# A change to a kernel

A Trainium2 kernel in raw Bass. Each change is traced through the code before it is run; then its result is given, and at the end why.

## The inputs

From the reference program:

~~~python
D_MODEL = 2048
BATCH = 1
SEQ = 512
DEPTH = 1
CHUNK = 64
D_RWKV = D_MODEL // 2
D_HGRN = D_MODEL - D_RWKV
RWKV_HEAD = 64
RWKV_HEADS = D_RWKV // RWKV_HEAD
DECAY_RANK = max(32, int(round(1.8 * D_RWKV ** 0.5 / 32)) * 32)
A_RANK = max(32, int(round(1.8 * D_RWKV ** 0.5 / 32)) * 32)
VRES_RANK = max(32, int(round(1.3 * D_RWKV ** 0.5 / 32)) * 32)
HGRN_EXPAND = 128
HGRN_HEADS = D_HGRN // HGRN_EXPAND
HGRN_HEAD_V = D_HGRN // HGRN_HEADS
RWKV_COLS = 4 * D_RWKV + DECAY_RANK + A_RANK
HGRN_COLS = 4 * D_HGRN
IN_COLS = RWKV_COLS + HGRN_COLS
ALPHA = (2 * DEPTH) ** 0.25
BETA = (8 * DEPTH) ** -0.25
LN_EPS = 1e-5
GN_EPS = 64e-5
RMS_EPS = 1e-5
LB_FLOOR = 1e-30
DEPTH_2 = 2
Q_BLOCK = 128
N_MIXERS = 2
EPS = 1e-6
A_HEADS = 16
A_NOPE = 128
A_ROPE = 64
A_QK = A_NOPE + A_ROPE
A_V = 128
A_Q_LORA = 512
A_KV_LORA = 512
A_WIDTH = A_HEADS * A_V
A_IN = A_Q_LORA + A_KV_LORA + A_ROPE + A_WIDTH
ROPE_THETA = 10000.0
B_HEADS = 8
B_HD = 128
B_V = 2 * B_HD
def setup_inputs(seed=0):
    out = dict(first_inputs(seed))
    for name, value in second_inputs(seed + 1).items():
        if name != "x":
            out[name + "_2"] = value
    return out
def setup_inputs(seed=0):
    import zlib
    import numpy as np
    out = dict(_drawn_inputs(seed))
    spreads = {}
    factors = {'w_decay_up': 8.0,
     'a0': 5.928,
     'k_k': 8.0,
     'k_a': 5.586,
     'ln_x_w': 5.898,
     'ln_x_b': 8.0,
     'g_norm_w': 4.612,
     'a_norm_2': 8.0,
     'a_q_norm_2': 8.0,
     'a_kv_norm_2': 8.0,
     'a_q_gain_2': 8.0,
     'a_k_gain_2': 8.0,
     'b_norm_2': 3.537,
     'b_q_gain_2': 6.818,
     'b_k_gain_2': 6.805,
     'b_lambda_q2_2': 11.087,
     'b_subln_2': 62.168,
     'b_lambda_k1_2': 4.473}
    for name, (base, spread) in spreads.items():
        noise = np.random.default_rng([zlib.crc32(name.encode()), seed]).standard_normal(out[name].shape)
        drawn = base * np.exp(spread * noise) if base else spread * noise
        out[name] = __import__('jax').numpy.asarray(drawn.astype(out[name].dtype))
    for name, factor in factors.items():
        out[name] = (out[name] * factor).astype(out[name].dtype)
    return out
~~~

## The kernel

This version passes the check below. Parts that the changes do not touch are left out, as marked.

~~~python
from contextlib import ExitStack
import numpy as np
import concourse.bass as bass
from concourse import mybir
ACT = mybir.ActivationFunctionType
ALU = mybir.AluOpType
AX = mybir.AxisListType
F32 = mybir.dt.float32
F32R = mybir.dt.float32r
I32 = mybir.dt.int32
P = 128
SEQ = 512
D_MODEL = 2048
KB = D_MODEL // P
TB = SEQ // P
D_RWKV = D_HGRN = D_MODEL // 2
CHUNK = 64
NC_R = SEQ // CHUNK
PAIRS = D_RWKV // P
# ... lines 20 to 37 left out
SLOTS = 4
UNIT_KB = 8
PIECES = 4
# ... lines 41 to 45 left out
U_GATE = U_OUT1 + 2 * KB
U_KPE = U_GATE + 2 * A_HEADS
U_LAT = U_KPE + 2
U_MLA = U_LAT + 16
# ... lines 50 to 66 left out
def constants():
# ... lines 68 to 86 left out
    rwkv.append(np.tile(np.arange(SEQ) % CHUNK != 0, (P, 1)))
# ... lines 88 to 94 left out
    hgrn.append(np.tile(np.arange(SEQ) % P != 0, (P, 1)))
# ... lines 96 to 107 left out
class Steps:
    def __init__(self, sem, names):
        self.sem, self.order, self.at = sem, names.split(), 0
        self.n = len(self.order)
        assert len(set(self.order)) == self.n
    def done(self, name, turn=0):
        return turn * self.n + (self.order.index(name) + 2)
# ... lines 115 to 122 left out
    def after(self, turns=1):
# ... lines 124 to 128 left out
T_GATE = T_OUT1 + KB
T_KPE = T_GATE + A_HEADS
T_LAT = T_KPE + 1
T_MLA = T_LAT + 2 * LB
# ... lines 133 to 154 left out
def build(nc, io):
    stack = ExitStack()
    with stack:
        sem = lambda name: stack.enter_context(nc.semaphore(name))
        steps_of = {"pe": [], "act": [], "dve": []}
        def steps(name, names):
            steps_of[name.split("_")[-1]].append(sem(name))
            return Steps(steps_of[name.split("_")[-1]][-1], names)
# ... lines 163 to 165 left out
        proj = [stack.enter_context(nc.psum_tensor(f"proj{b}", [P, 512], F32)) for b in range(4)]
        works = stack.enter_context(nc.psum_tensor("work", [P, 4 * 512], F32))
        work = [works[:, 512 * b:512 * (b + 1)] for b in range(4)]
# ... lines 169 to 189 left out
        hi_v = w_hi[:, :].rearrange("p (s k c) -> p s k c", s=SLOTS, k=UNIT_KB)
        lo_v = w_lo[:, :].rearrange("p (s k c) -> p s k c", s=SLOTS, k=UNIT_KB)
        xh, xl = ([tokens(x_parts[b // UNIT_KB][part][:, :], SEQ)[:, b % UNIT_KB] for b in range(KB)]
                  for part in range(2))
        mix_v = tokens(mix[:, :], SEQ)
        def p1(name, n):
            return par1[:, bass.ds(R1[name][0] + n, 1)]
# ... lines 197 to 200 left out
        w_loaded = [sem(f"w_loaded{s}") for s in range(SLOTS)]
# ... lines 202 to 206 left out
        w_used = sem("w_used")
# ... lines 208 to 223 left out
        def load_unit(sp, unit, slot, parts):
            sp.wait_ge(w_used, unit + 1)
# ... lines 226 to 236 left out
        def split_weights(pool):
            def split(s, unit, turn, pieces=PIECES):
                pool.wait_ge(w_loaded[s], 32 * turn + 32)
                pool.sem_inc(pool_waited, 1)
                part = lambda v, slot, q: v[:, slot, PIECE_KB * q:PIECE_KB * (q + 1)]
                for q in range(pieces):
                    pool.tensor_scalar(part(hi_v, s, q), part(raw_v, s, q), 1.0, 1.0,
                                       ALU.mult, ALU.mult).then_inc(hi_done, 1)
                for q in range(pieces):
                    pool.wait_ge(hi_done, PIECES * unit + q + 1)
                    pool.tensor_tensor(part(lo_v, s, q), part(raw_v, s, q), part(hi_v, s, q).bitcast(F32),
                                       ALU.subtract).then_inc(w_split, 1)
                if pieces < PIECES:
                    pool.sem_inc(hi_done, PIECES - pieces)
                    pool.sem_inc(w_split, PIECES - pieces)
# ... lines 252 to 266 left out
        def project(pe, unit, tile, bank, slot=0):
            for h in range(2):
                pe.wait_ge(w_split, PIECES * (unit + h + 1))
# ... lines 270 to 272 left out
                for k in range(UNIT_KB):
# ... lines 274 to 276 left out
                    if k == UNIT_KB - 1:
                        mm.then_inc(w_used, 1)
                    yield
        def tile_done(eng, last_unit):
            eng.wait_ge(w_used, SLOTS + last_unit + 1)
        def run(gen, parts=None):
            if parts is None:
                for _ in gen:
                    pass
            else:
                for _ in range(parts):
                    next(gen, None)
# ... lines 289 to 294 left out
        a1 = Arena(nc, stage_start, nc.sbuf_usable_end)
# ... lines 296 to 298 left out
        a1.at = nc.sbuf_usable_end // 32 * 32 - 4 * (2 * P + 64)
# ... lines 300 to 339 left out
        def start_pe(pe):
            pe.sem_inc(w_used, SLOTS)
            pe.wait_ge(ident_loaded, 16)
            part = project(pe, U_LORA, T_LORA, 3)
            for n in range(KB):
# ... lines 345 to 347 left out
                if n >= 4:
                    pe.wait_ge(S1_DVE.sem, S1_DVE.done(f"lo{n - 4}"))
# ... lines 350 to 355 left out
            for g in (2, 3):
                pe.wait_ge(S1_DVE.sem, S1_DVE.done(f"lo{4 * g + 3}"))
# ... lines 358 to 367 left out
        def start_act(act):
            load_rows1(act)
            for n in range(KB):
                act.wait_ge(S1_PE.sem, S1_PE.done(f"x{n}"))
                act.activation(x_blocks(0, n), tokens(work[n % 4][:, :], P), ACT.Copy).then_inc(S1_ACT.mark(f"hi{n}"), 1)
            act.wait_ge(S1_PE.sem, S1_PE.done("par1"))
            act.activation(par1[:, 0:N1], work[0][:, 0:N1], ACT.Copy).then_inc(S1_ACT.mark("par1"), 1)
            act.wait_ge(S1_ACT.sem, S1_ACT.done("par1"))
            act.activation(half1[:, 0:N1], par1[:, 0:N1], ACT.Copy, scale=0.5).then_inc(S1_ACT.mark("half1"), 1)
# ... lines 377 to 382 left out
        def par2_act(act):
            act.wait_ge(par2_turned, 1)
            act.activation(par2[:, 0:N2], work[1][:, 0:N2], ACT.Copy).then_inc(par2_made, 1)
            act.wait_ge(consts_loaded, 16 * N_CONST_DMAS)
        def start_dve(dve):
            for n in range(KB):
                dve.wait_ge(S1_ACT.sem, S1_ACT.done(f"hi{n}"))
                dve.tensor_tensor(x_blocks(1, n), tokens(work[n % 4][:, :], P), x_blocks(0, n).bitcast(F32),
                                  ALU.subtract).then_inc(S1_DVE.mark(f"lo{n}"), 1)
# ... lines 392 to 413 left out
        RSQRT = "half_bits guess rx rh rw rv ry sx sh out_"
        def rsqrt_steps(dve, steps, turn, scratch, y, w, out, tag=""):
# ... lines 416 to 688 left out
        def rwkv_act(act):
            act.wait_ge(LORA_DVE.sem, LORA_DVE.done("zero_y"))
            tile_done(act, U_LORA + 1)
            act.activation(yt(0), proj[3][:, :], ACT.Copy).then_inc(tile_free, 1)
            act.wait_ge(LORA_DVE.sem, LORA_DVE.done("s"))
            act.activation(wa[0:RANK, :], wa[0:RANK, :], ACT.Tanh).then_inc(lora_tanh, 1)
            def take_tiles(p, tiles):
                for j in tiles:
                    tile_done(act, U_RWKV + 8 * p + 2 * j + 1)
                    act.activation(yt(j), proj[j][:, :], ACT.Copy).then_inc(tile_free, 1)
# ... lines 699 to 713 left out
        def rwkv_prep_act(act, p):
            need = lambda steps, name: act.wait_ge(steps.sem, steps.done(name, p))
            act.activation(lora_s[:, :], lora[:, bass.ds(p * P, P)], ACT.Copy).then_inc(PR_ACT.mark("lora"), 1)
# ... lines 717 to 723 left out
            act.activation(sq_k, sh[:, K_], ACT.Square, scale=p1("k_k", p)).then_inc(PR_ACT.mark("sq"), 1)
# ... lines 725 to 734 left out
            for h, hs in enumerate(HEADS):
                ins = act.activation(k_over[HEADS[1 - h], :], k_s[hs, :], ACT.Copy)
# ... lines 737 to 739 left out
            for h, hs in enumerate(HEADS):
                ins = act.activation(ar_over[HEADS[1 - h]], ar[hs], ACT.Copy)
            ins.then_inc(PR_ACT.mark("ar_over"), 1)
        def turn_heads(act, dst, bank, over=0):
            for q in range(2):
                for h in range(2):
                    ins = act.activation(dst.rearrange("p (b q d) -> p b q d", q=2, d=64)[HEADS[h], :, q],
                                         work[bank][:, :].rearrange("p (b h d) -> p b h d", h=2, d=64)[HEADS[q], :, h ^ over],
                                         ACT.Copy)
            return ins
        def rwkv_within_act(act, p):
            need = lambda steps, name: act.wait_ge(steps.sem, steps.done(name, p))
            def odd_blocks_over(m, ready):
                need(RW_DVE, ready)
                for h, hs in enumerate(HEADS):
                    _, odd = halves(tri_t[hs, 0:SEQ // 2], m)
                    ins = act.activation(tri_over[HEADS[1 - h], :].rearrange("p (x m) -> p x m", m=m), odd, ACT.Copy)
# ... lines 757 to 770 left out
        def rwkv_chunks_act(act, p, prep, take=lambda j: None, behind=lambda: None):
            need = lambda steps, name: act.wait_ge(steps.sem, steps.done(name, p))
            need(RW_PE, "As")
            act.activation(ask[:, 1:NC_R, 0:64], tokens(work[2][:, 64:512], 64), ACT.Copy).then_inc(RW_ACT.mark("As"), 1)
# ... lines 775 to 777 left out
            act.activation(answers[:, 64:512], work[1][:, 64:512], ACT.Copy).then_inc(RW_ACT.mark("W0"), 1)
            need(RW_PE, "W1")
            act.activation(answers[:, 512:1024], work[2][:, :], ACT.Copy).then_inc(RW_ACT.mark("W1"), 1)
# ... lines 781 to 785 left out
            act.activation(g_sq, g_cen, ACT.Square).then_inc(RW_ACT.mark("gsq"), 1)
# ... lines 787 to 791 left out
        def rwkv_dve(dve):
# ... lines 793 to 799 left out
            dve.scalar_tensor_tensor(wa[:, :], diff, p1("mu", 32), yt(0), ALU.mult, ALU.add)\
# ... lines 801 to 804 left out
            with dve.Fori(0, PAIRS - 1) as i:
                rwkv_within_dve(dve, i)
                rwkv_chunks_dve(dve, i, rwkv_prep_dve(dve, i + 1))
            rwkv_within_dve(dve, PAIRS - 1)
            rwkv_chunks_dve(dve, PAIRS - 1, iter(()))
            stage_left(dve, [(RW_DVE.sem, RW_DVE.after(PAIRS))])
        def shift(dve, p, j, steps, name):
# ... lines 812 to 816 left out
            dve.scalar_tensor_tensor(sh[:, j], diff, p1("mu", 8 * j + p), yt(j), ALU.mult, ALU.add)\
               .then_inc(steps.mark("s_" + name), 1)
        def rwkv_prep_dve(dve, p):
# ... lines 820 to 822 left out
            yield from shift(dve, p, R_, PR_DVE, "r")
            yield
            yield from shift(dve, p, K_, PR_DVE, "k")
# ... lines 826 to 845 left out
            yield from rsqrt_steps(dve, PR_DVE, p, work[1][:, 16:32], small[:, 16:24], small[:, 40:48], small[:, 8:16])
# ... lines 847 to 858 left out
            done(dve.scalar_tensor_tensor(kk, sh[:, K_], p1("k_k", p), work[1][:, :], ALU.mult, ALU.mult), "kkn")
# ... lines 860 to 870 left out
            done(dve.tensor_tensor(ar[:, :, 1, :], tokens(sh[:, R_], 64), tokens(e_inc, 64), ALU.mult), "R")
            yield
            yield from shift(dve, p, V_, PR_DVE, "v")
# ... lines 874 to 922 left out
        def rwkv_chunks_dve(dve, p, prep):
# ... lines 924 to 960 left out
            done(dve.scalar_tensor_tensor(g_out, g_out, h1("gn_w", p), bonus, ALU.mult, ALU.add), "o1")
# ... lines 962 to 964 left out
            done(dve.scalar_tensor_tensor(mix_v[:, bass.ds(p, 1), :].rearrange("p a t -> p (a t)"), g_out, h1("gn_b", p),
                                          gate, ALU.add, ALU.mult), "out")
        class OutStage:
            def __init__(self, tag, number, unit, tile, source, o_hi, o_lo):
                self.number, self.unit, self.tile = number, unit, tile
                self.source, self.o_hi, self.o_lo = source, o_hi, o_lo
                self.hi = steps(f"{tag}_hi_act", " ".join(f"hi{k}" for k in range(KB)))
                self.lo = steps(f"{tag}_lo_dve", " ".join(f"lo{k}" for k in range(KB)))
                self.sum = sem(f"{tag}_sum")
        def out_half(pe, st_, i, j, h, ks=range(UNIT_KB)):
            unit, tile = st_.unit + 8 * i + 4 * h + j, st_.tile + 4 * i + j
            pe.wait_ge(w_split, PIECES * (unit + 1))
            if h == 0:
                pe.wait_ge(tile_free, tile - 3)
            s = (st_.unit + j) % SLOTS
            for k in ks:
                b = h * UNIT_KB + k
                pe.wait_ge(st_.lo.sem, st_.lo.done(f"lo{b}"))
                mm = multiply(pe, proj[j % 4][:, :], hi_v[:, s, k], lo_v[:, s, k],
                              st_.o_hi[b], st_.o_lo[b], b == 0, b == KB - 1)
# ... lines 985 to 996 stand in the diff
            with sp.Fori(0, KB // 4) as i:
                for h in range(2):
                    for j in range(4):
                        slot = (st_.unit + j) % SLOTS
                        load_unit(sp, st_.unit + 8 * i + 4 * h + j, slot,
                                  [(raw_v[:, slot, 4 * q:4 * q + 4],
                                    w[k:k + 512, bass.ds((4 * i + j) * P, P)].rearrange("(k p) c -> p k c", p=P))
                                   for q, k in ((0, 1024 * h), (1, 1024 * h + 512))])
        def out_split_act(act, st_, blocks):
            for k in blocks:
                act.activation(st_.o_hi[k], st_.source[:, k], ACT.Copy).then_inc(st_.hi.mark(f"hi{k}"), 1)
        def out_split_dve(dve, st_, blocks):
            for k in blocks:
                dve.wait_ge(st_.hi.sem, st_.hi.done(f"hi{k}"))
                dve.tensor_tensor(st_.o_lo[k], st_.source[:, k], st_.o_hi[k].bitcast(F32),
                                  ALU.subtract).then_inc(st_.lo.mark(f"lo{k}"), 1)
        FIRST, LAST = range(UNIT_KB), range(UNIT_KB, KB)
        def flat(ap):
            return ap.rearrange("p a t -> p (a t)")
        o_hi4 = tokens(nc.alloc_sbuf_tensor_at("o_hi4", [P, KB * SEQ], F32R, offset=stage_start)[:, :], SEQ)
        o_lo4 = tokens(nc.alloc_sbuf_tensor_at("o_lo4", [P, KB * SEQ], F32R, offset=o_start)[:, :], SEQ)
        OUT1 = OutStage("out1", 4, U_OUT1, T_OUT1, mix_v, *([v[:, b] for b in range(KB)] for v in (o_hi4, o_lo4)))
# ... lines 1019 to 1032 stand in the diff
        assert a3.at == OUT1.o_hi_at + 4 * UNIT_KB * SEQ
        hy = a3.take("hy", 4 * SEQ)
        hyt = tokens(hy[:, :], SEQ)
        ht = [None] * 10
        for n in (0, 1, 3, 2, 4, 5, 6, 7, 8, 9):
            ht[n] = a3.take(f"hg_tmp{n}", SEQ)
        c_hgrn = a3.take("c_hgrn", CH_END)
        sig = a3.take("sig", 2 * SEQ)
        AHEAD1 = ((8, 12), (12, 15))
# ... lines 1042 to 1059 left out
        def hgrn_project(pe, h):
            for j in range(4):
                yield from project(pe, U_HGRN + 8 * h + 2 * j, T_HGRN + 4 * h + j, j, U_HGRN + 2 * j)
        def hgrn_pe(pe):
            part = hgrn_project(pe, 1)
            for parts in hgrn_mix_pe(pe, 0, 14):
                run(part, 2 * parts)
            run(part)
            with pe.Fori(2, H_HEADS) as i:
                part = hgrn_project(pe, i)
# ... lines 1070 to 1076 stand in the diff
            stage_end(pe, 3, [(HG_PE.sem, HG_PE.after(H_HEADS))])
        def hgrn_mix_pe(pe, h, before=12):
            need = lambda steps, name: pe.wait_ge(steps.sem, steps.done(name, h))
            yield 2
            pe.wait_ge(HG_DVE.sem, HG_DVE.after(h))
            pe.wait_ge(tile_free, T_HGRN + 4 * h + HI + 1)
            for name, src, bank in (("it", hyt[:, HI], 1), ("kd", ht[9][:, :], 2)):
                if name == "kd":
                    yield before - 2
                    need(HG_DVE, "kd")
                for c in range(TB):
                    mm = pe.transpose(work[bank][:, c * P:(c + 1) * P], src[:, c * P:(c + 1) * P], ident)
                mm.then_inc(HG_PE.mark(name), 1)
            for c in range(TB):
                cs = slice(c * P, (c + 1) * P)
                mm = pe.matmul(work[3][:, cs], ht[2][:, cs], sig[:, cs], start=True, stop=True)
            mm.then_inc(HG_PE.mark("diag"), 1)
            for n, m in enumerate(H_LEVELS):
                yield 2
                need(HG_DVE, f"K{m}")
                if n == 0:
                    need(HG_ACT, "kd")
# ... lines 1099 to 1105 left out
                mm.then_inc(HG_PE.mark(f"L{m}"), 1)
# ... lines 1107 to 1109 left out
            mm.then_inc(HG_PE.mark("KV"), 1)
            yield 2
            need(HG_DVE, "a1")
            for c in range(TB):
# ... lines 1114 to 1118 left out
                pe.matmul(work[0][:, cs], i_t[:, cs], att[:, cs], start=(c == 0), stop=True)\
                  .then_inc(HG_PE.mark(f"O{c}"), 1)
            yield 1
            need(HG_ACT, "osq")
            for b in range(TB):
                mm = pe.matmul(work[2][:, b:b + 1], ht[8][:, b * P:(b + 1) * P], ones[:, 0:1], start=True, stop=True)
            mm.then_inc(HG_PE.mark("ss"), 1)
# ... lines 1126 to 1129 left out
            mm.then_inc(HG_PE.mark("inv"), 1)
        def hgrn_take_tiles(act, h):
            for j in range(4):
                tile_done(act, U_HGRN + 8 * h + 2 * j + 1)
                if j == HI:
                    for q, out in enumerate(straight_and_back(hyt[:, j])):
                        ins = act.activation(out, in_pairs(proj[j][:, :])[:, :, q], ACT.Copy)
                else:
                    ins = act.activation(hyt[:, j], proj[j][:, :], ACT.Copy)
# ... lines 1139 to 1143 left out
        def hgrn_act(act):
# ... lines 1145 to 1147 left out
            OUT1.hi.marked_in_loop(UNIT_KB)
            hgrn_mix_act(act, H_HEADS - 1, lambda n: out_split_act(act, OUT1, range(*AHEAD1[n])))
            stage_end(act, 3, [(HG_ACT.sem, HG_ACT.after(H_HEADS))])
        def hgrn_mix_act(act, h, split=lambda n: None):
            need = lambda steps, name: act.wait_ge(steps.sem, steps.done(name, h))
            chain = lambda: act.wait_ge(HG_ACT.sem, HG_ACT.so_far(h))
            step = lambda name, out, in_, func, **kw: act.activation(out, in_, func, **kw)\
                .then_inc(HG_ACT.mark(name), 1)
            t = [x[:, :] for x in ht]
            lb_col = lambda n: lbs[:, bass.ds(8 * n + h, 1)]
            act.wait_ge(tile_free, T_HGRN + 4 * h + HF + 1)
            step("af", t[0], hyt[:, HF], ACT.Abs)
            chain()
            step("ef", t[0], t[0], ACT.Exp, scale=-1.0)
            chain()
            step("lf", t[0], t[0], ACT.Ln, bias=1.0)
            act.activation(flat(o_hi4[:, bass.ds(h, 1), :]), flat(mix_v[:, bass.ds(h, 1), :]), ACT.Copy)\
               .then_inc(OUT1.hi.sem, 1)
            need(HG_DVE, "ls")
            step("dd", t[3], t[1], ACT.Abs, bias=lb_col(2))
            chain()
            step("e2", t[3], t[3], ACT.Exp, scale=-1.0)
            chain()
            step("l2", t[3], t[3], ACT.Ln, bias=1.0)
            need(HG_DVE, "clip")
            step("e", sig[:, :], sig[:, :], ACT.Exp, scale=-1.0)
            chain()
            step("l", sig[:, :], sig[:, :], ACT.Ln, bias=1.0)
            chain()
            step("s", sig[:, :], sig[:, :], ACT.Exp, scale=-1.0)
            need(HG_DVE, "lsn")
            step("k", t[2], t[2], ACT.Exp, bias=lb_col(1))
            need(HG_PE, "it")
            step("it", i_t[:, :], work[1][:, :], ACT.Copy)
            need(HG_DVE, "b")
            step("eb", t[6], t[4], ACT.Exp)
            need(HG_DVE, "dl")
            step("ekd", t[7], t[7], ACT.Exp)
            need(HG_DVE, "qz")
            split(0)
            for n, m in enumerate(H_LEVELS):
                need(HG_DVE, f"D{m}")
                d_even, d_odd = halves(de[n % 2][:, :], m)
                e_even, e_odd = halves(work[n % 2][:, :], m)
                act.activation(e_odd, d_odd, ACT.Exp)
                step(f"E{m}", e_even, d_even, ACT.Exp, scale=-1.0)
                if n == 0:
                    need(HG_PE, "kd")
# ... lines 1196 to 1204 stand in the diff
                hgrn_mix_dve(dve, h)
            OUT1.lo.marked_in_loop(UNIT_KB)
            hgrn_mix_dve(dve, H_HEADS - 1, lambda blocks: out_split_dve(dve, OUT1, blocks))
            stage_end(dve, 3, [(HG_DVE.sem, HG_DVE.after(H_HEADS))])
        def hgrn_mix_dve(dve, h, split=lambda blocks: None):
            need = lambda steps, name: dve.wait_ge(steps.sem, steps.done(name, h))
            chain = lambda: dve.wait_ge(HG_DVE.sem, HG_DVE.so_far(h))
            done = lambda ins, name: ins.then_inc(HG_DVE.mark(name), 1)
            t = [x[:, :] for x in ht]
            lb_col = lambda n: lbs[:, bass.ds(8 * n + h, 1)]
            need(HG_ACT, "lf")
# ... lines 1216 to 1222 left out
            done(dve.tensor_scalar(sig[:, :], hy[:, 0:2 * SEQ], -40.0, None, ALU.max), "clip")
            dve.wait_ge(OUT1.hi.sem, h + 2)
            part = lambda v: flat(v[:, bass.ds(h, 1), :])
            dve.tensor_tensor(part(o_lo4), part(mix_v), part(o_hi4).bitcast(F32), ALU.subtract).then_inc(OUT1.lo.sem, 1)
            need(HG_ACT, "dd")
            dve.wait_ge(HG_DVE.sem, HG_DVE.done("lsn", h))
            done(dve.tensor_scalar(t[1], t[1], lb_col(1), lb_col(0), ALU.add, ALU.max), "mx")
            need(HG_ACT, "l2")
            chain()
            done(dve.tensor_tensor(t[1], t[1], t[3], ALU.add), "lf")
# ... lines 1233 to 1237 left out
            need(HG_ACT, "s")
            done(dve.tensor_tensor(sig[:, :], sig[:, :], hy[:, 0:2 * SEQ], ALU.mult), "qz")
            need(HG_ACT, "ekd")
            for q, left in enumerate(straight_and_back(t[7])):
                ins = dve.tensor_tensor(in_pairs(t[9])[:, :, q], in_pairs(t[2])[:, :, q], left, ALU.mult)
            done(ins, "kd")
            chain()
            done(dve.tensor_tensor(t[5], sig[:, 0:SEQ], t[6], ALU.mult), "qh")
# ... lines 1246 to 1251 left out
            def add_level(n):
                m = H_LEVELS[n]
                need(HG_PE, f"L{m}")
# ... lines 1255 to 1262 left out
            for n, m in enumerate(H_LEVELS):
                if n + 1 < len(H_LEVELS):
                    differences(n + 1)
                need(HG_ACT, f"E{m}")
                if n >= 2:
                    need(HG_PE, f"L{H_LEVELS[n - 2]}")
                e_odd = halves(work[n % 2][:, :], m)[1]
                q_odd = halves(sig[:, 0:SEQ], m)[1]
                done(dve.tensor_tensor(qe[n % 2][:, :].rearrange("p (x m) -> p x m", m=m), q_odd, e_odd, ALU.mult),
                     f"Q{m}")
                for q, e in enumerate(straight_and_back(work[n % 2][:, :])):
                    ins = dve.tensor_tensor(blocks(tokens(ke[n % 2][:, :], P), m, q), blocks(in_pairs(t[2])[:, :, q], m, q),
# ... lines 1275 to 1287 stand in the diff
            for c in range(1, TB):
                new = hst[:, (c % 2) * P:(c % 2) * P + P]
                kv = work[1][:, (c - 1) * P:c * P]
                if c == 1:
                    done(dve.tensor_copy(new, kv), "S1")
                else:
                    chain()
                    if c == 3:
# ... lines 1296 to 1309 stand in the diff
                               start=True, stop=True)
            return mm
        STRIP = 32
        def strip(bank, row):
            return bank[row * STRIP:(row + 1) * STRIP, :]
        def row_sums(pe, bank, row, block, left=None, first=True, last=True):
            left = ones[:, 0:STRIP] if left is None else left
            return pe.matmul(strip(bank, row), left, block, start=first, stop=last)
        def rows_by_token(pe, bank, rows):
# ... lines 1319 to 1329 left out
        assert a4.at == OUT1.o_hi_at
# ... lines 1331 to 1334 left out
        acc_d = a4.take("sum_d", SEQ)
        acc_q = a4.take("sum_d2", SEQ)
        kl = lambda text: " ".join(text.format(k) for k in range(KB))
        LS_PE = steps("ln_shift_pe", "sums values")
        LS_DVE = steps("ln_shift_dve", "zero_d zero_q mean")
        d_made = sem("d_made")
        d_squared = sem("d_squared")
        d_added = sem("d_added")
# ... lines 1343 to 1352 stand in the diff
            pe.wait_ge(LS_DVE.sem, LS_DVE.done("mean"))
            token_values(pe, work[1], n_small[:, 0:4]).then_inc(LS_PE.mark("values"), 1)
            with pe.Fori(1, KB // 4) as i:
                for h in range(2):
                    for j in range(4):
                        run(out_half(pe, OUT1, i, j, h))
            pe.wait_ge(d_added, KB)
            token_sums(pe, work[0], acc_d, lambda b: 2 * b)
# ... lines 1361 to 1363 left out
        def out1_act(act):
            out_split_act(act, OUT1, range(AHEAD1[-1][1], KB))
            with act.Fori(0, KB) as c:
                act.wait_ge(d_made, c + 1)
                act.wait_ge(d_summed, c + 1)
                act.activation(q4[:, :], d4[:, :], ACT.Square).then_inc(d_squared, 1)
            stage_end(act, 4, [(d_squared, KB)])
        def out1_dve(dve):
            out_split_dve(dve, OUT1, range(AHEAD1[-1][1], KB))
# ... lines 1373 to 1376 left out
            def add_tile(i, j):
                c = 4 * i + j
                dve.tensor_tensor(res[:, c], xh[c].bitcast(F32), xl[c].bitcast(F32), ALU.add).then_inc(OUT1.sum, 1)
                dve.wait_ge(OUT1.sum, c + 1)
                tile_done(dve, out_last_unit(OUT1, i, j))
                dve.scalar_tensor_tensor(res[:, c], res[:, c], ALPHA, proj[j % 4][:, :],
# ... lines 1383 to 1389 left out
                dve.wait_ge(tile_free, OUT1.tile + c + 1)
# ... lines 1391 to 1413 left out
        for n in range(2):
            g_tanh.append(a6.take(f"gate_tanh{n}", SEQ))
        raw_at = a6.at
        for n in range(2):
            g_raw.append(a6.take(f"gate_raw{n}", SEQ))
# ... lines 1419 to 1428 left out
        LN_ACT = steps("ln_act", kl("h{0} hi{0}") + " " + kl("sq{0}") + " rinv")
        LN_DVE = steps("ln_dve", "e mm var pos mean zero " + RSQRT + " " +
                       " ".join(f"c{k} n{k}" + (f" lo{k - 1}" if k else "") for k in range(KB)) +
                       f" lo{KB - 1} " + kl("a{0}") + " ms " + tagged("r_"))
# ... lines 1433 to 1441 left out
        class GATES:
            unit, tile, o_hi, o_lo, lo = U_GATE, T_GATE, xh, xl, LN_DVE
        def lat_pe(pe):
# ... lines 1445 to 1448 left out
            run(out_ahead(pe, GATES, ()))
            for j in range(2):
                run(out_half(pe, GATES, 0, j, 1))
            pe.wait_ge(LN_DVE.sem, LN_DVE.done(f"a{KB - 1}"))
            token_sums(pe, work[0], lsq[0], lambda b: b).then_inc(LN_PE.mark("sums"), 1)
            run(out_half(pe, GATES, 0, 2, 1))
            pe.wait_ge(LN_DVE.sem, LN_DVE.done("r_out_"))
            token_values(pe, work[1], n_small[:, 56:60]).then_inc(LN_PE.mark("rinv"), 1)
            run(out_half(pe, GATES, 0, 3, 1))
            with pe.Fori(1, A_HEADS // 4) as i:
                for h in range(2):
                    for j in range(4):
                        run(out_half(pe, GATES, i, j, h))
# ... lines 1462 to 1490 left out
        def lat_act(act):
# ... lines 1492 to 1495 left out
            for k in range(KB):
                act.wait_ge(LN_DVE.sem, LN_DVE.done(f"n{k}"))
                act.activation(mix_v[:, k], mix_v[:, k], ACT.Identity, bias=p2("ln_b", k)).then_inc(LN_ACT.mark(f"h{k}"), 1)
                act.wait_ge(LN_ACT.sem, LN_ACT.done(f"h{k}"))
                act.activation(xh[k], mix_v[:, k], ACT.Copy, scale=p2("a_norm", k)).then_inc(LN_ACT.mark(f"hi{k}"), 1)
            for k in range(KB):
                if k >= 2:
                    act.wait_ge(LN_DVE.sem, LN_DVE.done(f"a{k - 2}"))
                act.activation(sq[k % 2][:, :], mix_v[:, k], ACT.Square).then_inc(LN_ACT.mark(f"sq{k}"), 1)
            act.wait_ge(LN_PE.sem, LN_PE.done("rinv"))
            act.activation(r_all[:, :], work[1][:, :], ACT.Copy).then_inc(LN_ACT.mark("rinv"), 1)
# ... lines 1507 to 1519 left out
            act.activation(g_tanh[0][:, :], k_rope[:, :], ACT.Square).then_inc(POS_ACT.mark("sqp"), 1)
            act.wait_ge(POS_PE.sem, POS_PE.done("ssp"))
            act.activation(ss_rope[:, :], work[0][:, 0:TB], ACT.Copy).then_inc(POS_ACT.mark("ssp"), 1)
            for k in range(2 * LB):
# ... lines 1524 to 1528 left out
                act.activation(lsq[min(k % LB, 1)][:, :], lat[:, k], ACT.Square).then_inc(LN2_ACT.mark(f"sq{k}"), 1)
# ... lines 1530 to 1534 left out
        def latent_high(act, blocks):
            for k in blocks:
                act.wait_ge(LN2_DVE.sem, LN2_DVE.done(f"n{k}"))
                act.activation(lat_hi[:, k], normed(k), ACT.Copy).then_inc(LN2_ACT.mark(f"hi{k}"), 1)
        def lat_dve(dve):
# ... lines 1540 to 1554 left out
            def low(k):
                dve.wait_ge(LN_ACT.sem, LN_ACT.done(f"hi{k}"))
                done(dve.scalar_tensor_tensor(xl[k], mix_v[:, k], p2("a_norm", k), xh[k].bitcast(F32),
                                              ALU.mult, ALU.subtract), f"lo{k}")
            for k in range(KB):
                done(dve.tensor_tensor(mix_v[:, k], res[:, k], work[2][:, :], ALU.subtract), f"c{k}")
                chain()
                done(dve.scalar_tensor_tensor(mix_v[:, k], mix_v[:, k], p2("ln_w", k), work[3][:, :],
# ... lines 1563 to 1572 left out
            def take_gates(i):
                for j in range(4):
                    c = 4 * i + j
                    tile_done(dve, out_last_unit(GATES, i, j))
                    dve.tensor_tensor(g_raw[j % 2][:, :], proj[j % 4][:, :], r_all[:, :], ALU.mult)\
                       .then_inc(tile_free, 1)
                    dve.wait_ge(gate_tanh, c + 1)
                    dve.scalar_tensor_tensor(flat(mix2_v[:, bass.ds(c, 1), :]), g_tanh[j % 2][:, :], 1.0,
# ... lines 1581 to 1652 left out
        def token_rinv(dve, steps, sums):
            dve.wait_ge(steps.sem, steps.so_far())
            dve.tensor_scalar(work[0][:, 16:20], sums, 1.0 / D_MODEL, EPS, ALU.mult, ALU.add)\
               .then_inc(steps.mark("ms"), 1)
# ... lines 1657 to 1673 left out
        def latent_norm(dve, x, name):
            chain = lambda: dve.wait_ge(LN2_DVE.sem, LN2_DVE.so_far())
            done = lambda ins, step: ins.then_inc(LN2_DVE.mark(step), 1)
# ... lines 1677 to 1682 left out
            for k in range(LB):
                if LB * x + k == 2 * LB - 1:
                    dve.wait_ge(LN2_DVE.sem, LN2_DVE.done(f"lo{LB}"))
# ... lines 1686 to 1689 left out
        def latent_low(dve, k):
            dve.wait_ge(LN2_ACT.sem, LN2_ACT.done(f"hi{k}"))
            dve.tensor_tensor(lat_lo[:, k], normed(k), lat_hi[:, k].bitcast(F32), ALU.subtract)\
               .then_inc(LN2_DVE.mark(f"lo{k}"), 1)
# ... lines 1694 to 1763 left out
        def mla_project(pe, i):
            unit, tile = U_MLA + 4 * i, T_MLA + 7 * i
            for j in range(7):
                pe.wait_ge(w_split, PIECES * (unit + UNIT_OF[j] + 1))
                pe.wait_ge(tile_free, tile + (j - 2 if j < 3 else j - 3))
                s = (U_MLA + UNIT_OF[j]) % SLOTS
                for n, k in enumerate(BLOCKS_OF[j]):
# ... lines 1771 to 1773 left out
                    if n == LB - 1:
                        mm.then_inc(mla_tile if j in (0, 3, 4) else w_used, 1)
                    yield
        MLA_AHEAD = 20
        def mla_pe(pe):
            part = mla_project(pe, 0)
            pe.wait_ge(LN2_DVE.sem, LN2_DVE.done(f"lo{LB - 1}"))
# ... lines 1781 to 1785 left out
            for k in range(LB, 2 * LB):
                pe.wait_ge(LN2_DVE.sem, LN2_DVE.done(f"lo{k}"))
# ... lines 1788 to 1887 left out
        def rope_square(act, p):
            tile_done(act, U_MLA + 4 * p + 1)
            act.activation(m_sq[2][:, :], proj[MLA_BANK(2)][:, :], ACT.Square).then_inc(MA_ACT.mark("sq2"), 1)
        def mla_heads_act(act, p, split=lambda blocks: None):
            need = lambda steps, name: act.wait_ge(steps.sem, steps.done(name, p))
            for n, j, x in ((0, 0, m_q[0]), (1, 1, m_q[1]), (3, 3, m_k[0]), (4, 4, m_k[1])):
                act.wait_ge(tile_free, T_MLA + 7 * p + j + 1)
                act.activation(m_sq[n][:, :], x[:, :], ACT.Square).then_inc(MA_ACT.mark(f"sq{n}"), 1)
            split(range(0, 3))
            need(MA_PE, "rows")
            act.activation(m_e[0][:, :], work[2][:, :], ACT.Copy).then_inc(MA_ACT.mark("rows"), 1)
            split(range(3, 4))
            def take_values(h):
                act.wait_ge(tile_free, T_MLA + 7 * p + 5 + h)
                tile_done(act, U_MLA + 4 * p + UNIT_OF[5 + h])
                act.activation(m_vr[h][:, :], proj[MLA_BANK(5 + h)][:, :], ACT.Copy).then_inc(tile_free, 1)
            take_values(0)
            high = lambda out, x, name: act.activation(out, x, ACT.Copy).then_inc(MA_ACT.mark(name), 1)
# ... lines 1906 to 1910 left out
            for h in range(2):
                need(MA_PE, f"vt{h}")
                act.activation(m_vt[h][:, :], work[h][:, :], ACT.Copy).then_inc(MA_ACT.mark(f"vt{h}"), 1)
# ... lines 1914 to 1960 left out
        def mla_heads_dve(dve, p, take_next, split=lambda blocks: None):
# ... lines 1962 to 1977 left out
            done(dve.tensor_scalar(by_head(work[3][:, 0:8]), rows_in(work[2], 0, 2), A_QK * EPS, None, ALU.add), "ms")
# ... lines 1979 to 2039 left out
        def add_tile(dve, st_, i, j, group=None):
# ... lines 2041 to 2044 left out
            dve.tensor_tensor(out, h, proj[j % 4][:, :], ALU.add).then_inc(tile_free, 1)
# ... lines 2046 to 2053 left out
        def out2_act(act):
# ... lines 2055 to 2059 left out
            def square(c):
                act.wait_ge(tile_free, T_OUT2 + c + 1)
                act.wait_ge(h_summed, c + 2)
                act.activation(sq[0][:, :], flat(mix_v[:, bass.ds(c, 1), :]), ACT.Square).then_inc(h_squared, 1)
# ... lines 2064 to 2077 left out
        def norm_b_high(act, blocks):
            for k in blocks:
                act.activation(xh[k], mix_v[:, k], ACT.Copy, scale=p2("b_norm", k)).then_inc(NB_ACT.mark(f"hi{k}"), 1)
        def norm_b_low(dve, blocks):
            for k in blocks:
                dve.wait_ge(NB_ACT.sem, NB_ACT.done(f"hi{k}"))
                dve.scalar_tensor_tensor(xl[k], mix_v[:, k], p2("b_norm", k), xh[k].bitcast(F32),
                                         ALU.mult, ALU.subtract).then_inc(NB_DVE.mark(f"lo{k}"), 1)
# ... lines 2086 to 2161 left out
        def diff_project(pe, h, tiles=range(8)):
            for j in tiles:
                yield from project(pe, U_DIFF + 16 * h + 2 * j, T_DIFF + 8 * h + j, j % 4, U_DIFF + 2 * j)
        def diff_pe(pe):
            part = diff_project(pe, 0, (0,))
            for k in range(KB):
                pe.wait_ge(NB_DVE.sem, NB_DVE.done(f"lo{k}"))
# ... lines 2169 to 2176 left out
            pe.wait_ge(DP_DVE.sem, DP_DVE.done("l2"))
# ... lines 2178 to 2254 left out
        def diff_act(act):
# ... lines 2256 to 2260 left out
            act.activation(d_r[:, :], work[1][:, :], ACT.Copy).then_inc(NB_ACT.mark("rinv"), 1)
# ... lines 2262 to 2274 left out
        def diff_heads_act(act, p, before_scores=lambda: None, split=lambda k: None):
            need = lambda steps, name: act.wait_ge(steps.sem, steps.done(name, p))
            act.wait_ge(DI_DVE.sem, DI_DVE.after(p))
            for j, x in enumerate((d_q[0], d_q[1], d_k[0], d_k[1])):
                act.wait_ge(tile_free, T_DIFF + 8 * p + j + 1)
                act.activation(d_sq[j][:, :], x[:, :], ACT.Square).then_inc(DI_ACT.mark(f"sq{j}"), 1)
            need(DI_PE, "rows")
            act.activation(d_vt[:, 0:SEQ], work[2][:, :], ACT.Copy).then_inc(DI_ACT.mark("rows"), 1)
# ... lines 2283 to 2286 left out
            for c in range(2):
                act.activation(dq_hi[c][:, :], d_q[c][:, :], ACT.Copy).then_inc(DI_ACT.mark(f"hq{c}"), 1)
# ... lines 2289 to 2292 left out
            for c in range(2):
                need(DI_DVE, f"k{c}")
                act.activation(dk_hi[c][:, :], d_k[c][:, :], ACT.Copy).then_inc(DI_ACT.mark(f"hk{c}"), 1)
            before_scores()
            gate_tanh_of(1)
            for k in dpipe:
# ... lines 2299 to 2308 left out
                if 1 <= k <= TB:
# ... lines 2310 to 2312 left out
                    act.activation(d_pt[:, :], work[2][:, :], ACT.Copy).then_inc(DI_ACT.mark(f"pT{k - 1}"), 1)
                if k >= 2:
                    need(DI_PE, f"V{k - 2}")
                    act.activation(tokens(d_v[:, :], SEQ)[:, :, (k - 2) * P:(k - 1) * P], tokens(work[3][:, 0:256], P),
                                   ACT.Copy).then_inc(DI_ACT.mark(f"o{k - 2}"), 1)
                    if k in (3, TB + 1):
# ... lines 2319 to 2321 left out
                        act.activation(by_half(d_sqs[:, 0:2 * SEQ]), by_half(d_v[:, :]), ACT.Square)\
                           .then_inc(DI_ACT.mark(f"osq{x}"), 1)
# ... lines 2324 to 2363 left out
        def diff_heads_dve(dve, p, before_scores=lambda: None, behind_scores=lambda: None):
# ... lines 2365 to 2369 left out
            def take(j, dst):
                chain()
                tile_done(dve, U_DIFF + 16 * p + 2 * j + 1)
                dve.tensor_tensor(dst, proj[j % 4][:, :], d_r[:, :], ALU.mult).then_inc(tile_free, 1)
# ... lines 2374 to 2472 left out
        def out3_act(act):
            out_split_act(act, OUT3, range(AHEAD3[-1][1], KB))
            with act.Fori(0, KB // 4) as i:
                for b in range(TB):
                    act.wait_ge(OT_PE.sem, OT_PE.done(f"t{b}", i))
                    cols = bass.ds(4 * P * i, 4 * P)
                    act.activation(y_tok_v[:, b, cols], work[b][:, :], ACT.Copy).then_inc(OT_ACT.mark(f"b{b}"), 1)
# ... lines 2480 to 2577 left out
~~~

## The check

Each version is built for the chip and then run in the instruction-level simulator with its race detector on. The run must end, and the outputs must be finite and agree with the reference within bounds. A version can fail by a data race, a semaphore race, a deadlock, NaN or inf, wrong values, a read of memory that it has not written, or a refusal by the build. The simulator fills memory that was never written with NaN and refuses most reads of bytes that still belong to an earlier tile. The race detector takes semaphore waits and drains, with what follows from them, as order. Queue order serves between TensorE's matmuls and transposes, except in the row-tile case below; on another engine it does not order a compute instruction's write after an earlier compute instruction's read, whatever the distance. It also counts as data races, when nothing orders them, two engines on one PSUM bank and 32-partition quadrant, reads included; two matmuls from different row tiles of one tiling mode into one bank and quadrant; and two Pool instructions in which different Q7 cores both read or both write the same 16 partitions, the cores being counted from each operand's start partition. A wait on an engine's compute instruction covers its earlier compute instructions. Most reads of SBUF or PSUM bytes last written under another tensor's name are refused, padding included.

## Change 1, to the kernel above

~~~diff
--- before.py
+++ after.py
@@ -985,12 +985,24 @@
                 if k == UNIT_KB - 1:
                     mm.then_inc(w_used, 1)
                 yield
-        def out_ahead(pe, st_, pieces):
+        def out_ahead(pe, st_, pieces, fourth=0):
             for j in range(4):
                 yield from out_half(pe, st_, 0, j, 0)
             for first, end in pieces:
                 for j in range(3):
                     yield from out_half(pe, st_, 0, j, 1, range(first - UNIT_KB, end - UNIT_KB))
+            if fourth:
+                yield from out_half(pe, st_, 0, 3, 1, range(fourth))
+        def out_last_blocks(pe, st_, tiles):
+            s = lambda j: (st_.unit + j) % SLOTS
+            pe.wait_ge(st_.hi.sem, st_.hi.done(f"hi{KB - 1}"))
+            for j in tiles:
+                for w in (hi_v, lo_v):
+                    pe.matmul(proj[j][:, :], w[:, s(j), UNIT_KB - 1], st_.o_hi[KB - 1], start=False, stop=False)
+            pe.wait_ge(st_.lo.sem, st_.lo.done(f"lo{KB - 1}"))
+            for j in tiles:
+                pe.matmul(proj[j][:, :], hi_v[:, s(j), UNIT_KB - 1], st_.o_lo[KB - 1], start=False, stop=True)\
+                  .then_inc(w_used, 1)
         def out_last_unit(st_, i, j):
             return st_.unit + 8 * i + 4 + j
         def out_weights(sp, st_, w):
@@ -1019,14 +1031,14 @@
         OUT1.o_hi_at = stage_start
         hl = lambda text: " ".join(text.format(m) for m in H_LEVELS)
         HG_PE = steps("hg_pe", "it kd diag " + hl("L{0}") + " KV O0 O1 O2 O3 ss inv")
-        HG_ACT = steps("hg_act", "af ef lf dd e2 l2 e l s k it eb ekd " + hl("E{0}").replace("E64", "E64 kd") + " o osq")
+        HG_ACT = steps("hg_act", "af ef lf dd e2 l2 e l s k it eb ekd " + hl("E{0}").replace("E64", "E64 kd") + " osq")
         hg_steps = ["ls lsn clip mx lf b dl qz kd qh D64"]
         for n, m in enumerate(H_LEVELS):
             if n + 1 < len(H_LEVELS):
                 hg_steps.append(f"D{H_LEVELS[n + 1]}")
             hg_steps.append(f"Q{m} K{m}")
             hg_steps.append("att" if n == 0 else "m{0} a{0}".format(H_LEVELS[n - 1]))
-        hg_steps.append("m1 a1 S1 S2 S3 ms " + RSQRT + " o1 out")
+        hg_steps.append("m1 a1 S1 S2 S3 o1 ms " + RSQRT + " out")
         HG_DVE = steps("hg_dve", " ".join(hg_steps))
         hgrn_consts = sem("hgrn_consts")
         a3 = Arena(nc, stage_start + 4 * UNIT_KB * SEQ, nc.sbuf_usable_end)
@@ -1070,7 +1082,7 @@
                 for parts in hgrn_mix_pe(pe, i - 1):
                     run(part, 2 * parts)
                 run(part)
-            part = out_ahead(pe, OUT1, AHEAD1)
+            part = out_ahead(pe, OUT1, AHEAD1, fourth=2)
             for parts in hgrn_mix_pe(pe, H_HEADS - 1, 9):
                 run(part, 2 * parts)
             run(part)
@@ -1196,9 +1208,7 @@
                     step("kd", kd_t[:, :], work[2][:, :], ACT.Copy)
                     split(1)
             need(HG_PE, "O3")
-            step("o", t[7], work[0][:, :], ACT.Copy)
-            chain()
-            step("osq", t[8], t[7], ACT.Square)
+            step("osq", t[8], work[0][:, :], ACT.Square)
         def hgrn_dve(dve):
             dve.wait_ge(hgrn_consts, 16)
             with dve.Fori(0, H_HEADS - 1) as h:
@@ -1275,13 +1285,13 @@
                                             blocks(e, m, q), ALU.mult)
                 done(ins, f"K{m}")
                 if n == 0:
-                    split(range(*AHEAD1[0]))
+                    split(range(8, 10))
                     need(HG_PE, "diag")
                     done(dve.tensor_tensor(tokens(att[:, :], 2 * P), tokens(work[3][:, :], 2 * P),
                                            repeat(c_hgrn[:, CH_EYE:CH_EYE + 2 * P], TB // 2), ALU.mult), "att")
                 else:
                     add_level(n - 1)
-                if 3 <= n < 6:
+                if 1 <= n < 6:
                     split(range(n + 9, n + 10))
             add_level(len(H_LEVELS) - 1)
             need(HG_PE, "KV")
@@ -1296,14 +1306,14 @@
                         need(HG_PE, "O1")
                     done(dve.scalar_tensor_tensor(new, hst[:, ((c - 1) % 2) * P:((c - 1) % 2) * P + P],
                                                   t[6][:, c * P - 1:c * P], kv, ALU.mult, ALU.add), f"S{c}")
+            need(HG_ACT, "osq")
+            done(dve.scalar_tensor_tensor(t[9], work[0][:, :], p1("g_norm", h), sig[:, SEQ:2 * SEQ], ALU.mult, ALU.mult),
+                 "o1")
             need(HG_PE, "ss")
             done(dve.tensor_scalar(work[2][:, 16:20], work[2][:, 0:4], 1.0 / P, RMS_EPS, ALU.mult, ALU.add), "ms")
             rsqrt(dve, HG_DVE, h, work[2][:, 16:24], h_small[:, 0:4], h_small[:, 8:12], h_small[:, 4:8])
             need(HG_PE, "inv")
-            done(dve.tensor_tensor(t[9], t[7], work[3][:, :], ALU.mult), "o1")
-            chain()
-            done(dve.scalar_tensor_tensor(mix_v[:, bass.ds(PAIRS + h, 1), :].rearrange("p a t -> p (a t)"), t[9],
-                                          p1("g_norm", h), sig[:, SEQ:2 * SEQ], ALU.mult, ALU.mult), "out")
+            done(dve.tensor_tensor(flat(mix_v[:, bass.ds(PAIRS + h, 1), :]), t[9], work[3][:, :], ALU.mult), "out")
         def token_sums(pe, bank, block, column):
             for b in range(TB):
                 mm = pe.matmul(bank[:, bass.ds(column(b), 1)], block[:, b * P:(b + 1) * P], ones[:, 0:1],
@@ -1343,10 +1353,9 @@
         d_summed = sem("d_summed")
         all_summed = sem("all_summed")
         def out1_pe(pe):
-            for j in range(3):
-                run(out_half(pe, OUT1, 0, j, 1, range(AHEAD1[-1][1] - UNIT_KB, UNIT_KB)))
-            part = out_half(pe, OUT1, 0, 3, 1)
-            run(part, 5)
+            out_last_blocks(pe, OUT1, range(3))
+            part = out_half(pe, OUT1, 0, 3, 1, range(2, UNIT_KB))
+            run(part, 3)
             pe.wait_ge(tile_free, OUT1.tile + 1)
             token_sums(pe, work[2], res[:, 0], lambda b: b).then_inc(LS_PE.mark("sums"), 1)
             run(part)
~~~

### Trace

1. The hunks in order.
- `out_ahead` gains `fourth`. A new `out_last_blocks` touches proj[0..2], hi_v/lo_v, OUT1.hi/lo and w_used.
- HG_ACT loses "o". HG_DVE moves "o1" ahead of "ms".
- The last-head PE part uses `fourth=2`.
- ACT squares work[0] straight into t[8].
- DVE splits blocks 8,9 at n=0, then 10..14 at n=1..5.
- DVE forms o1 from work[0], the gain and sig into t[9]; "out" is t[9] times work[3].
- `out1_pe` finishes block 15 for tiles 0..2, then runs tile 3 from k=2.

2. Which blocks of tile 3 are multiplied, and once each? `out_half(pe, st_, 0, 3, 0)` gives b=0..7, the new piece `range(fourth)` gives b=8,9, and `range(2, UNIT_KB)` gives b=10..15. That is sixteen blocks, each once. Start falls at b==0 and stop at b==15. w_used rises only at k==7, so unit U_OUT1+7 increments once.
Tiles 0..2 get 0..7, 8..11, 12..14 from AHEAD1, then block 15.

3. Can the early wait for unit U_OUT1+7 stall? `pe.wait_ge(w_split, PIECES * (unit + 1))` needs that unit loaded and split. `sp.wait_ge(w_used, unit + 1)` asks for U_OUT1+8. With the seed of SLOTS=4, this is met when units through U_OUT1+3 are finished. Those are the h=0 halves, issued as parts 1..32. Units +4..+6 need not be finished. The slot (U_OUT1+3)%4 is reused only after its h=0 weights were read. Lines 226 to 236 of `load_unit` are left out, but the printed wait does not depend on later PE work.

4. Does moving lo10 and lo11 later make PE and DVE wait on each other? H_LEVELS is taken as 64,32,16,8,4,2,1, which the step names E64, D64 and m1 fit. With before=9, the PE runs 4 parts, then 14, so 18 before kd. Levels n=0..2 bring it to 30.
- n=3 runs parts 31..34, the last two being b=8,9 of tile 0. DVE makes lo8 and lo9 at n=0, after K64, with no need of a PE level result.
- n=4 runs 35..38: b=10,11, then 8,9 of tile 1. lo11 comes at DVE n=2 after `add_level(1)`, which needs L32. L64, L32, L16 and L8 are already issued.
- n=5 runs 39..42, all blocks at or below 11.
- n=6 runs 43..46, reaching b=13. lo13 comes at DVE n=4 after `add_level(3)`, needing L8, issued at n=3.
- The next yield reaches b=14; lo14 needs L4 through `add_level(4)`, issued at n=4.
There is no cycle. Any yield in lines 1107 to 1109 falls after all levels are issued, where only lo14 could be awaited and DVE n=5 has what it needs.

5. Do the ACT highs arrive for those lows? split(0) makes hi8..hi11 before the level loop and split(1) makes hi12..hi14 at n=0. DVE waits hi10 at n=1 and hi14 at n=5. The lo marks run 8,9,10,...,14, then 15 in `out1_dve`, matching the name order.

6. `out_last_blocks`: `done("hi15")` is 15+2=17. Increments are the seed of 1 implied by the +2 convention (DVE uses `h + 2`), 8 in the heads, 7 in the splits, 1 in `out1_act`, total 17. Only ACT marks it, so no other increment meets the wait.
hi15 does not wait on the PE's block-15 matmuls, so no cycle forms. lo15 comes from DVE after hi15 and before its tile adds.
For each tile the terms are w_hi·o_hi, w_lo·o_hi and w_hi·o_lo. The weight slice is [128,128] and the block [128,512], one bank. The start flag is False, so the bits set by b=0 make them add. The Trainium skill's PSUM page states this, and says a `first_mm` clears only its own bank, so work-bank groups do no harm. The w_split waits for units +4..+6 were made in `out_ahead` on this same queue. The body of `multiply` is left out; operand types are the same F32R views it is given.
w_used increments come in order j=0,1,2, so `tile_done` for unit +4+j is met only after tile j's last matmul.

7. Order of marks: DVE code issues S3, o1, ms, rsqrt, out; the list reads "S1 S2 S3 o1 ms" + RSQRT + " out". ACT issues only osq after the levels, and the list agrees. Among printed lines nothing waits for "o". PE waits for "osq".

8. Does DVE's read of work[0] collide with anything? `need(HG_ACT, "osq")` puts it after ACT's read, and osq follows O3, the last PE write there. Meanwhile PE writes work[2] (ss), another bank. The next head's first writer of work[0] is ACT's E64, behind `need(HG_DVE, "D64")`, which covers o1. At the end of the last head PE passes DVE's out through stage ends before work[0] is used again; their body is left out, and "out" remains the last mark, so `HG_DVE.after` still covers o1.

9. Is t[9] free for o1 and ready for out? Its kd value is read by the PE transposes, before O3 on the queue, hence before osq. For the read, `need(HG_PE, "inv")` follows rsqrt's result, a later DVE instruction than o1. The wait therefore covers o1, although the `chain()` was dropped. The next kd write comes after D and ACT waits that cover out; PE never reads the new t[9].

10. sig's upper half is the gate made at "qz" and is now read earlier than before. The next clip overwrites it; waits that cover "out" cover o1 too. t[7] is no longer written by ACT "o"; its only printed uses are ekd and the kd product, so no reader is orphaned.

11. Without ACT's `chain()`, does osq race on t[8]? An earlier ACT access, even if de shares that buffer, is covered: O3 follows a1, which follows E1. The previous head's PE read of t[8] precedes its inv and out. Square reads PSUM and writes fp32 SBUF, legal. The o1 instruction has one PSUM tensor and one SBUF tensor plus a column scalar, legal; out has one PSUM input as well.

12. Values: the old result was (o·inv)·g·z; the new one is (o·g·z)·inv. This changes rounding only, and osq squares the same values. The magnitudes stay finite.

13. `out1_pe` runs b=10..12 and then waits `tile_free` for tile 0. DVE's add of tile 0 needs w_used from `out_last_blocks`, already issued. Then b=13..15 follow, with lo15 already made. No cycle.

14. No fault was found. The riskiest new access is DVE's late read of work[0] into t[9], closed by `need(HG_ACT, "osq")` before and `need(HG_PE, "inv")` after. The remaining risk lies in left-out lines. The forecast is a pass.

Verdict before the run: it passes the check (chance of passing: 87 in 100).

### Result

The version passed the check. It also gave the right result on a Trainium2 chip.

## Why change 1 passed

A near version failed with a data race:

~~~text
PsumBankConflict: PSUM bank conflict (core 0): DVE READ(work) and the earlier Activation READ(work) both use PSUM bank 4, partitions 0-31, and nothing orders them: the earlier instruction is Activation instruction #438 and engine DVE is only synchronized with Activation instructions through #437.
Prior Instruction I-13296 : ACT Activation wait:S[hg_pe]>=R[Activation_tmp_13293] out=[dt.float32@hg_tmp8_114_set:[[512, 128], [1, 512]]] in=[dt.float32@work_set:[[2048, 128], [1, 512]], 0, 1, 0] func=ActivationFunctionType.Square  update:S[hg_act]++1
[cut]
~~~

From that version to this one:

~~~diff
--- before.py
+++ after.py
@@ -1307,5 +1307,5 @@
                     done(dve.scalar_tensor_tensor(new, hst[:, ((c - 1) % 2) * P:((c - 1) % 2) * P + P],
                                                   t[6][:, c * P - 1:c * P], kv, ALU.mult, ALU.add), f"S{c}")
-            need(HG_PE, "O3")
+            need(HG_ACT, "osq")
             done(dve.scalar_tensor_tensor(t[9], work[0][:, :], p1("g_norm", h), sig[:, SEQ:2 * SEQ], ALU.mult, ALU.mult),
                  "o1")
~~~

The easiest place to break was DVE's new read of `work[0]`. In the earlier kernel only ACT read the O0 to O3 result from that bank, in `step("o", t[7], work[0][:, :], ACT.Copy)`. DVE then worked from `t[7]`. Now `step("osq", t[8], work[0][:, :], ACT.Square)` and the "o1" product both read it, and both become possible once O3 is done. `need(HG_ACT, "osq")` puts DVE's read after ACT's.

The near version had `need(HG_PE, "O3")` there. That wait orders DVE after the matmuls, but not against ACT's Square, which waits on the same PE step. Its message names the pair: DVE READ(work) against the Activation Square into `hg_tmp8`, instruction #438, with DVE synchronized only through #437. Bank 4 is `work[0]`, counted after the four `proj` banks.

The deciding rule comes from the check and its message: two engines on one PSUM bank and quadrant conflict, reads included. The Trainium skill's PSUM page agrees: a ScalarE read with a VectorE read raised `PSUM_COLLISION` and mostly returned wrong data. The near version on a chip: not run.

The deferred blocks hold too: `out_last_blocks` waits for hi15 and lo15 before using them.

The trace in hindsight. Step 8 decided it: `need(HG_ACT, "osq")` orders the two reads of `work[0]`, exactly the pair in the near version's message. The counts hold on recount: step 2's sixteen blocks for tile 3; step 4's 18 parts before kd and 30 through n=2; step 6's 1+8+7+1 = 17 against `done("hi15")`.

Several closings rested on left-out lines: step 3 on the rest of `load_unit`, step 4 on the level values, step 6 on the seed and the body of `multiply`, step 8 on the stage ends, and step 9 on the wait before "inv". The simulator pass settles these for the checker, and the chip run gave the right result.

To carry over. When a change drops a PSUM-to-SBUF copy so that ScalarE and VectorE both read one bank, check that one engine waits for the other's read. A wait by both on the same matmul leaves the two reads unordered.
